# A change to a kernel

A Trainium2 kernel in Tile. Each change is traced through the code before it is run; then its result is given, and at the end why.

## The inputs

From the reference program:

~~~python
D_MODEL = 2048
BATCH = 1
SEQ = 256
DEPTH = 1
GDN_HEADS = 8
GDN_HEAD_DIM = 128
GDN_WIDTH = GDN_HEADS * GDN_HEAD_DIM
CONV_WIDTH = 4
GDN_CHUNK = 64
MOBA_HEADS = 8
MOBA_HEAD_DIM = 128
MOBA_WIDTH = MOBA_HEADS * MOBA_HEAD_DIM
MOBA_BLOCK = 256
MOBA_TOPK = 3
MOBA_QCHUNK = 128
NORM_EPS = 1e-6
NEG_INF = -1e30
SPLITS = (3 * GDN_WIDTH, GDN_WIDTH, GDN_HEADS, GDN_HEADS, 3 * MOBA_WIDTH, MOBA_WIDTH, D_MODEL, D_MODEL)
IN_WIDTH = 3 * GDN_WIDTH + GDN_WIDTH + 2 * GDN_HEADS + 3 * MOBA_WIDTH + MOBA_WIDTH + 2 * D_MODEL
kernel_name = "hybrid_gdn_moba_gated_merge"
_drawn_inputs = setup_inputs
def setup_inputs(seed: int = 0) -> dict:
    key = jax.random.key(seed)
    ks = jax.random.split(key, 12)
    f32 = jnp.float32
    x = jax.random.normal(ks[0], (BATCH, SEQ, D_MODEL), f32)
    pre_norm_w = 1.0 + 0.05 * jax.random.normal(ks[1], (DEPTH, D_MODEL), f32)
    w_in = jax.random.normal(ks[2], (DEPTH, D_MODEL, IN_WIDTH), f32) * (D_MODEL ** -0.5)
    conv_w = jax.random.normal(ks[3], (DEPTH, CONV_WIDTH, 3 * GDN_WIDTH), f32) * (CONV_WIDTH ** -0.5)
    a_log = jnp.log(jax.random.uniform(ks[4], (DEPTH, GDN_HEADS), f32, minval=1.0, maxval=16.0))
    dt = jnp.exp(jax.random.uniform(ks[5], (DEPTH, GDN_HEADS), f32, minval=np.log(1e-3), maxval=np.log(1e-1)))
    dt_bias = dt + jnp.log(-jnp.expm1(-dt))
    gdn_norm_w = 1.0 + 0.05 * jax.random.normal(ks[6], (DEPTH, GDN_HEAD_DIM), f32)
    w_branch_a = jax.random.normal(ks[7], (DEPTH, GDN_WIDTH, D_MODEL), f32) * (GDN_WIDTH ** -0.5)
    w_branch_b = jax.random.normal(ks[8], (DEPTH, MOBA_WIDTH, D_MODEL), f32) * (MOBA_WIDTH ** -0.5)
    w_out = jax.random.normal(ks[9], (DEPTH, D_MODEL, D_MODEL), f32) * (D_MODEL ** -0.5)
    post_norm_w = 1.0 + 0.05 * jax.random.normal(ks[10], (DEPTH, D_MODEL), f32)
    return {"x": x, "pre_norm_w": pre_norm_w, "w_in": w_in, "conv_w": conv_w, "a_log": a_log,
            "dt_bias": dt_bias, "gdn_norm_w": gdn_norm_w, "w_branch_a": w_branch_a,
            "w_branch_b": w_branch_b, "w_out": w_out, "post_norm_w": post_norm_w}
def setup_inputs(seed=0):
    import zlib
    import numpy as np
    out = dict(_drawn_inputs(seed))
    spreads = {}
    factors = {}
    for name, (base, spread) in spreads.items():
        noise = np.random.default_rng([zlib.crc32(name.encode()), seed]).standard_normal(out[name].shape)
        drawn = base * np.exp(spread * noise) if base else spread * noise
        out[name] = __import__('jax').numpy.asarray(drawn.astype(out[name].dtype))
    for name, factor in factors.items():
        out[name] = (out[name] * factor).astype(out[name].dtype)
    return out
~~~

## The kernel

This version passes the check below. Parts that the changes do not touch are left out, as marked.

~~~python
from contextlib import ExitStack
import concourse.bass as bass
import concourse.tile as tile
from concourse import mybir
from concourse.masks import make_identity
from concourse._compat import with_exitstack
F32 = mybir.dt.float32
F32R = mybir.dt.float32r
BF16 = mybir.dt.bfloat16
AF = mybir.ActivationFunctionType
ALU = mybir.AluOpType
AX = mybir.AxisListType
P = 128
EPS = 1e-6
NEG = -1e30
WARM = 2
WARM2 = 1
STATS = 1, 2, 4, 5
PG_WAIT = 3.5
PGT_WAIT = 0.5
D_WAIT = 7
SC_WAIT = 4
T_WAIT = (5, 4, 4, 4)
M_WAIT = 2
W_WAIT = 5
L_WAIT = 4.5
LC_WAIT = 5.5
INV = (0.6, 2)
SLOW = 8
V_WAIT = 8
SV_WAIT = 1
OS_WAIT = 3
# ... lines 33 to 36 left out
ORDER = (
    "q0 mv0 zg0 q1 kq2 kq3 zg1 v0 v1 v2 ga0 zm0 zm1 mv1 v3 mk0 mk1 mk2 mk3 ga1 ga2 ua0 ua1"
).split()
class Halves:
    def __init__(self, *halves):
        self.halves = halves
    def __getitem__(self, i):
        p, k, *rest = i
        n = self.halves[0].shape[1]
        first = k.start if isinstance(k, slice) else k
        o = first // n * n
        k = slice(k.start - o, k.stop - o) if isinstance(k, slice) else k - o
        return self.halves[first // n][(p, k, *rest)]
class Queue:
    def __init__(self):
        self.items = []
        self.wait = 0.0
    def add(self, gen):
        self.items.append(gen)
    def tick(self):
        self.wait -= 0.5
        while self.items and self.wait <= 1e-6:
            try:
                self.wait += next(self.items[0])
            except StopIteration:
                self.items.pop(0)
        if not self.items:
            self.wait = 0.0
    def drain(self):
        while self.items:
            self.tick()
# ... lines 68 to 83 left out
):
    nc = tc.nc
    B, S, D = x.shape
    NT = S // P
    KT = D // P
    H = a_log.shape[1]
    HD = gdn_norm_w.shape[1]
    GW = H * HD
    NTAP = conv_w.shape[1]
    assert B == 1 and NT == 2 and HD == P and H == 8
    xf = x.rearrange("b s d -> (b s) d")
    of = out.rearrange("b s d -> (b s) d")
# ... lines 96 to 99 left out
    CQ, CK, CV, CZ = 0, GW, 2 * GW, 3 * GW
    CMQ = 4 * GW + 2 * H
    CMK, CMV, CMZ = CMQ + GW, CMQ + 2 * GW, CMQ + 3 * GW
    CGA = CMQ + 4 * GW
    CGB = CGA + D
    cst = ctx.enter_context(tc.tile_pool(name="cst", bufs=1))
    big = ctx.enter_context(tc.tile_pool(name="big", bufs=1))
    wraw = ctx.enter_context(tc.tile_pool(name="wraw", bufs=3))
    wspl = ctx.enter_context(tc.tile_pool(name="wspl", bufs=3))
    wk = ctx.enter_context(tc.tile_pool(name="wk", bufs=2))
    dram = ctx.enter_context(tc.tile_pool(name="dram", bufs=1, space=bass.MemoryType.DRAM))
    early = ExitStack()
    wf = early.enter_context(tc.tile_pool(name="wf", bufs=8))
    acc = ctx.enter_context(tc.tile_pool(name="acc", bufs=4, space=bass.MemoryType.PSUM))
    aux = ctx.enter_context(tc.tile_pool(name="aux", bufs=4, space=bass.MemoryType.PSUM))
    def acc_tile(name):
        return acc.tile([P, 512], F32, tag="acc", name=name)
    def aux_tile(name):
        return aux.tile([P, 512], F32, tag="aux", name=name)
    gq, vq, mq = Queue(), Queue(), Queue()
    aq, bq = [Queue(), Queue()], [Queue(), Queue()]
    after = [0]
    extra = []
    held = []
    def tick():
        after[0] -= 0.5
        for q in (gq, vq, mq, *(() if held else aq + bq), *extra):
            q.tick()
    pin = tc.keep_in_program_order
    def mm(*args, **kwargs):
        return pin(nc.tensor.matmul(*args, **kwargs))
    def tr(*args):
        return pin(nc.tensor.transpose(*args))
    NCV = 3 * GW // P
    nba = 2 * H
    ZG = (0, 348, 696, GW + nba)
    ZW, ZBA = ZG[3] - ZG[2], GW - ZG[2]
    nrow = cst.tile([KT, P], F32, name="nrow")
    rawk = [big.tile([P, KT // 2, 512], F32, tag=f"g{i}", name=f"rawf_k{i}") for i in range(2)]
    ones = cst.tile([P, P], F32, name="ones")
# ... lines 140 to 149 left out
    prow = big.tile([P, P], F32, tag="ga", name="prow")
    xall = big.tile([P, NT, D], F32, tag="u1", name="x")
    xs = [xall[:, t, :] for t in range(NT)]
    for c in range(KT // 2):
        for t in range(NT):
            cs = slice(c * 256, (c + 1) * 256)
            nc.sync.dma_start(xs[t][:, cs], xf[t * P : (t + 1) * P, cs])
        for k in range(2 * c, 2 * c + 2):
            c0 = 0 if k else P
            nc.sync.dma_start(rawk[k // 8][:, k % 8, c0:], w_in[k * P : (k + 1) * P, CK + c0 : CK + 512])
    ident = cst.tile([P, P], F32, name="ident")
    make_identity(nc, ident)
    rstd = cst.tile([P, NT], F32, name="rstd")
    epst = cst.tile([P, 1], F32, name="epst")
    nc.vector.memset(epst, EPS)
    pin(nc.scalar.copy(rstd, epst.to_broadcast([P, NT])))
    nc.vector.memset(prow, 0.0)
    nc.sync.dma_start(prow[0 : NTAP * NCV, :], conv_w.rearrange("o t (m p) -> (o t m) p", p=P))
    nc.sync.dma_start(prow[NTAP * NCV : NTAP * NCV + 1, :], gdn_norm_w)
    adrow = cst.tile([1, nba], F32, name="adrow")
    nc.sync.dma_start(adrow[:, :H], a_log)
    nc.sync.dma_start(adrow[:, H:], dt_bias)
    mask_t = cst.tile([P, P], F32, name="mask_t")
    nc.gpsimd.memset(mask_t, 0.0)
    nc.gpsimd.affine_select(
        out=mask_t, in_=mask_t, compare_op=ALU.is_ge, fill=NEG, base=0, pattern=[[1, P]], channel_multiplier=-1
    )
    tri_u = cst.tile([P, P], F32, name="tri_u")
    nc.gpsimd.memset(tri_u, 1.0)
    nc.gpsimd.affine_select(
        out=tri_u, in_=tri_u, compare_op=ALU.is_ge, fill=0.0, base=0, pattern=[[1, P]], channel_multiplier=-1
    )
    mask_m = cst.tile([P, 2 * P], F32, name="mask_m")
    nc.gpsimd.memset(mask_m, 0.0)
    nc.gpsimd.affine_select(
        out=mask_m[:, P:],
        in_=mask_m[:, P:],
        compare_op=ALU.is_ge,
        fill=NEG,
        base=0,
        pattern=[[-1, P]],
        channel_multiplier=1,
    )
    xps = [cst.tile([P, NTAP - 1 + S], F32, name=f"xp_{i}") for i in range(3)]
    for xp in xps:
        nc.gpsimd.memset(xp[:, 0 : NTAP - 1], 0.0)
    xpi = [0]
    splits, fourth = [0], []
    def split(raw, shape, name):
        splits[0] += 1
        pool = fourth[0] if fourth and splits[0] % 4 == 0 else wspl
        hi = pool.tile(shape, F32R, tag="hi", name=f"hi_{name}")
        lo = pool.tile(shape, F32R, tag="lo", name=f"lo_{name}")
        nc.scalar.copy(hi, raw)
        nc.vector.tensor_tensor(lo, raw, hi.bitcast(F32), op=ALU.subtract)
        return hi, lo
    ncol = cst.tile([P, KT], F32, name="ncol")
    hT = Halves(*(big.tile([P, KT // 2, 2 * S], F32R, tag=f"hT{i}", name=f"hT_{i}") for i in range(2)))
    ssx = cst.tile([P, NT, 4], F32, name="ssx")
    def turn(c):
        pts = [aux_tile(f"hTp_{c}_{i}") for i in range(1 if c else 2)]
        pts = [pts[0][:, :S], pts[-1][:, S:]]
        for k in range(2):
            for t in range(NT):
                f = (2 * c + k) * P
                tr(pts[k][:, t * P : (t + 1) * P], xs[t][:, f : f + P], ident)
        return pts
    def turned(c, pt):
        hi = wspl.tile([P, 2, 512], F32R, tag="hi", name=f"hi_k0_{c}")
        lo = wspl.tile([P, 2, 512], F32R, tag="lo", name=f"lo_k0_{c}")
        for i in range(2):
# ... lines 221 to 237 left out
            )
            parts.append((hi[:, i], lo[:, i]))
    def stats(c):
        cs = slice(c * 512, (c + 1) * 512)
        for t in range(NT):
            j0 = wk.tile([P, 512], BF16, tag="jy", name=f"jx_{c}_{t}")
            if t == 0:
                pin(nc.scalar.activation(j0, xs[t][:, cs], AF.Square, accum_out=ssx[:, t, c : c + 1]))
            else:
                pin(
                    nc.vector.scalar_tensor_tensor(
                        j0, xs[t][:, cs], 1.0, xs[t][:, cs], op0=ALU.mult, op1=ALU.mult, accum_out=ssx[:, t, c : c + 1]
                    )
                )
    nrstd = cst.tile([P, NT], F32, name="nrstd")
    qscale = cst.tile([P, NT], F32, name="qscale")
    dgs = [wf.tile([P, P], F32, tag="f256", name=f"dg_{t}") for t in range(NT)]
    def root():
        pin(nc.scalar.activation(rstd, rstd, AF.Sqrt, bias=epst, scale=1.0 / D))
    def factors():
        pin(nc.vector.reciprocal(rstd, rstd))
        pin(nc.vector.tensor_scalar_mul(nrstd, rstd, -1.0))
        pin(nc.vector.tensor_scalar_mul(qscale, rstd, float(HD) ** -0.5))
        for t in range(NT):
            pin(nc.vector.tensor_scalar_mul(dgs[t], ident, rstd[:, t : t + 1]))
    parts = []
    def first_products(k, part):
        for m in range(4):
            ms, pt = slice(m * P, (m + 1) * P), pfirst[m]
            if (k, m) == (0, 0):
                if part == 0:
                    (h, l), x = (p[:, ms] for p in parts[0]), hT[:, 0, :]
                    mm(pt[:, :S], h, x[:, :S], start=False, stop=False)
                    mm(pt[:, :S], l, x[:, :S], start=False, stop=False)
                    mm(pt[:, S:], h, x[:, S:], start=False, stop=False)
            elif part == 0:
                mm(pt, parts[k][0][:, ms], hT[:, k, :], start=(k == 0), stop=False)
            else:
                mm(pt[:, :S], parts[k][1][:, ms], hT[:, k, :S], start=False, stop=(k == KT - 1))
    pnc = aux_tile("pnc")
    tr(pnc[:, :KT], nrow, ident[:KT, :KT])
    pin(nc.vector.tensor_copy(ncol, pnc[:, :KT]))
    pt = turn(0)
    for i in range(WARM2):
        mm(warm[:, :P], ones, ones, start=True, stop=True)
    turned(0, pt)
    for c in range(KT // 2):
        for i, part in ((0, 0), (0, 1), (1, 0), (1, 1)):
            if (i, part) == ((1, 0), (0, 1), (0, 0), (0, 1))[min(c, 3)] and 2 * c + 2 < KT:
                if c < 3 or c % 2:
                    pts = [turn(c + 1 + j) for j in range(1 if c < 3 else 2)]
                if c == STATS[-1] + 1:
                    factors()
                turned(c + 1, pts.pop(0))
                if c == STATS[-1]:
                    root()
            if (i, part) == (0, c < 2) and c in STATS:
                stats(STATS.index(c))
                if c == STATS[-1]:
                    pin(nc.vector.tensor_reduce(rstd, ssx, axis=AX.X, op=ALU.add))
            first_products(2 * c + i, part)
    rrow = cst.tile([P, S], F32, name="rrow")
    prr = aux_tile("prr")
    for t in range(NT):
        mm(prr[:, t * P : (t + 1) * P], ones, dgs[t], start=True, stop=True)
    nc.vector.tensor_copy(rrow, prr[:, :S])
    pcol = cst.tile([P, P], F32, name="pcol")
    pcp = aux_tile("pcp")
    tr(pcp[:, :P], prow, ident)
    mm(pcp[:, P : P + nba], ones[0:1, :], adrow, start=True, stop=True)
    nc.vector.tensor_copy(pcol, pcp[:, :P])
    nad = cst.tile([P, nba], F32, name="nad")
    nc.vector.tensor_copy(nad, pcp[:, P : P + nba])
    na, dtb = nad[:, :H], nad[:, H:]
    def proj_t(col, name):
        pts = [acc_tile(f"a_{name}_{m}") for m in range(2)]
        for kb in range(2):
            raw = wraw.tile([P, 8, 256], F32, tag="raw", name=f"raw_{name}_{kb}")
            nc.sync.dma_start(
                raw, w_in[kb * 1024 : (kb + 1) * 1024, col : col + 256].rearrange("(k p) c -> p k c", p=P)
            )
            for m in range(2):
                hi, lo = split(raw[:, :, m * P : (m + 1) * P], [P, 8, P], f"{name}_{kb}_{m}")
                for kk in range(8):
                    k = kb * 8 + kk
                    mm(pts[m], hi[:, kk, :], hT[:, k, :], start=(k == 0), stop=False)
                    mm(pts[m][:, :S], lo[:, kk, :], hT[:, k, :S], start=False, stop=(k == KT - 1))
                    if kk % 4 == 3:
                        tick()
        return pts
    def proj_n(w, col, stat, nk, name, width=512, bank=acc_tile):
        pts = [bank(f"a_{name}_{t}")[:, :width] for t in range(NT)]
        for kb in range(nk // 4):
            raw = wraw.tile([P, 4, width], F32, tag="raw", name=f"raw_{name}_{kb}")
            nc.sync.dma_start(raw, w[kb * 512 : (kb + 1) * 512, col : col + width].rearrange("(k p) c -> p k c", p=P))
            for u in range(2):
                hi, lo = split(raw[:, 2 * u : 2 * u + 2, :], [P, 2, width], f"{name}_{kb}_{u}")
                for kk in range(2):
                    k = kb * 4 + u * 2 + kk
                    for t in range(NT):
                        sh = stat[:, k, t * P : (t + 1) * P]
                        sl = stat[:, k, S + t * P : S + (t + 1) * P]
                        mm(pts[t], sh, hi[:, kk, :], start=(k == 0), stop=False)
                        mm(pts[t], sh, lo[:, kk, :], start=False, stop=False)
                        mm(pts[t], sl, hi[:, kk, :], start=False, stop=(k == nk - 1))
                    tick()
        return pts
    beta = cst.tile([P, NT, H], F32, name="beta")
    gcol = cst.tile([P, NT, H], F32, name="gcol")
    gx = cst.tile([P, H], F32, name="gx")
    dec = big.tile([P, H, 3 * P], F32, tag="u1", name="dec")
    late = []
    decaying = [True]
    def decays():
        pbt = [pt[:, ZBA:ZW] for pt in pzg]
        zz = cst.tile([P, NT, H], F32, name="zz")
        sp = cst.tile([P, NT, H], F32, name="sp")
        for t in range(NT):
            pa_ = pbt[t][:, H:]
            pin(nc.vector.scalar_tensor_tensor(zz[:, t, :], pa_, rstd[:, t : t + 1], dtb, op0=ALU.mult, op1=ALU.add))
        for t in range(NT):
            pb_ = pbt[t][:, :H]
            pin(nc.scalar.activation(beta[:, t, :], pb_, AF.Exp, scale=nrstd[:, t : t + 1]))
        pin(nc.scalar.activation(sp, zz, AF.Abs))
        pin(nc.scalar.activation(sp, sp, AF.Exp, scale=-1.0))
        pin(nc.scalar.activation(na, na, AF.Exp))
        pin(nc.scalar.activation(sp, sp, AF.Ln, bias=ones[:, 0:1]))
        pin(nc.vector.scalar_tensor_tensor(sp, zz, 0.0, sp, op0=ALU.max, op1=ALU.add))
        pin(
            nc.vector.scalar_tensor_tensor(
                sp, sp, -1.0, na.unsqueeze(1).to_broadcast([P, NT, H]), op0=ALU.mult, op1=ALU.mult
            )
        )
        nc.vector.tensor_scalar_add(beta, beta, 1.0)
        nc.vector.reciprocal(beta, beta)
        yield 0.5
        for f in late:
            f()
        yield PG_WAIT
        pg = aux_tile("pg")
        mm(pg[:, 0:nba], tri_u, sp, start=True, stop=True)
        mm(pg[:, nba : nba + H], ones, sp[:, 0, :], start=True, stop=True)
        nc.vector.tensor_copy(gcol, pg[:, 0:nba].rearrange("p (t h) -> p t h", t=NT))
        nc.vector.tensor_tensor(gx, pg[:, nba : nba + H], gcol[:, 0, :], op=ALU.subtract)
        yield PGT_WAIT
        pgt = aux_tile("pgt")
        tr(pgt[0:nba, :P], gcol.rearrange("p t h -> p (t h)"), ident)
        grs = cst.tile([nba, P], F32, name="grs")
        nc.vector.tensor_copy(grs, pgt[0:nba, :P])
        g_d = dram.tile([nba, P], F32, name="g_d")
        nc.gpsimd.dma_start(g_d, grs)
        grow = big.tile([P, NT, H, P], F32, tag="z0", name="grow")
        nc.gpsimd.dma_start(
            grow.rearrange("p t h n -> p (t h n)"),
            g_d.rearrange("a n -> (a n)").unsqueeze(0).broadcast_to([P, nba * P]),
        )
        yield D_WAIT
        for h in range(0, H, 2):
            for h_ in (h, h + 1):
                for t in range(NT):
                    pin(
                        nc.vector.scalar_tensor_tensor(
                            dec[:, h_, 2 * t * P : (2 * t + 1) * P],
                            grow[:, t, h_, :],
                            gcol[:, t, h_ : h_ + 1],
                            mask_t,
                            op0=ALU.subtract,
                            op1=ALU.add,
                        )
                    )
            nc.vector.tensor_tensor(
                dec[:, h : h + 2, P : 2 * P],
                grow[:, 1, h : h + 2, :],
                gx[:, h : h + 2].unsqueeze(2).to_broadcast([P, 2, P]),
                op=ALU.add,
            )
            yield 1
        for h in range(0, H, 2):
            pin(nc.scalar.activation(dec[:, h : h + 2, :], dec[:, h : h + 2, :], AF.Exp))
            if h + 2 < H:
                yield 1
        decaying.pop()
    def halves(pt, name):
        y = wf.tile([P, S], F32, tag="f256", name=f"y_{name}")
        nc.scalar.copy(y, pt[:, S:])
        nc.vector.tensor_tensor(y, pt[:, :S], y, op=ALU.add)
        return y
    def conv_silu(y, m, late=None):
        xp = xps[xpi[0] % 3]
        xpi[0] += 1
        nc.vector.tensor_tensor(xp[:, NTAP - 1 :], y, rrow, op=ALU.mult)
        nc.scalar.activation(y, xp[:, 0:S], AF.Copy, scale=pcol[:, m : m + 1])
        for j in range(1, NTAP):
            nc.vector.scalar_tensor_tensor(
                y, xp[:, j : j + S], pcol[:, j * NCV + m : j * NCV + m + 1], y, op0=ALU.mult, op1=ALU.add
            )
        if late is None:
            nc.scalar.activation(y, y, AF.Silu)
        else:
            late.append(lambda: pin(nc.scalar.activation(y, y, AF.Silu)))
    HG = H // 2
    gsl, gvt = [], []
    for g in range(2):
        gt = big.tile([P, HG * 6 * P + NT * HG * P], F32, tag=f"g{g}", name=f"gdn_{g}")
        gsl.append(gt[:, : HG * 6 * P].rearrange("p (h n) -> p h n", h=HG))
        gvt.append(gt[:, HG * 6 * P :].rearrange("p (t h e) -> p t h e", t=NT, h=HG))
    def sl(h):
        return gsl[h // HG][:, h % HG, :]
    def vt(t, h):
        return gvt[h // HG][:, t, h % HG, :]
    nrm = cst.tile([P, 2, NT, H], F32, name="nrm")
    ssk, ssq = nrm[:, 0], nrm[:, 1]
    cj = cst.tile([P, NT, H], F32, name="cj")
    sk = cst.tile([P, NT, H], F32, name="sk")
    ssoo = cst.tile([P, NT, H], F32, name="ssoo")
    fo = cst.tile([P, NT, H], F32, name="fo")
    l_d = dram.tile([4, H, 64, 64], F32, name="l_d")
    t_d = dram.tile([4, H, 64, 64], F32, name="t_d")
    sc_left = [H]
    def score_pair(h, kT, qT):
        kqs = []
        for m in range(2):
            kq = big.tile([P, 2, 2 * S], F32R, tag=("tt", "tw")[m], name=f"kq_{h + m}")
            for i, y in enumerate((kT[m], qT[m])):
                nc.scalar.copy(kq[:, i, :S], y)
                nc.vector.tensor_tensor(kq[:, i, S:], y, kq[:, i, :S].bitcast(F32), op=ALU.subtract)
            kqs.append(kq)
        yield SC_WAIT
        pq = aux_tile(f"qt_{h}")
        for m in range(2):
            for t in range(NT):
                i = 2 * m + t
                tr(pq[:, i * P : (i + 1) * P], qT[m][:, t * P : (t + 1) * P], ident)
        for m in range(2):
            for t in range(NT):
                i = 2 * m + t
                jq = wk.tile([P, P], BF16, tag="jq", name=f"jq_{h + m}_{t}")
                nc.scalar.activation(
                    jq, pq[:, i * P : (i + 1) * P], AF.Square, accum_out=ssq[:, t, h + m : h + m + 1]
                )
            yield from scores(h + m, kqs[m])
        for b in range(4):
            t, p_ = b // 2, b % 2
            c0 = t * 4 * P + p_ * 64
            nc.gpsimd.dma_start(
                l_d[b, h : h + 2].rearrange("h j i -> j h i"),
                gsl[h // HG][p_ * 64 : p_ * 64 + 64, h % HG : h % HG + 2, c0 : c0 + 64],
            )
    def scores(h, kq):
        p1 = aux_tile(f"s1_{h}")
        p2 = aux_tile(f"s2_{h}")
        for t, pt in enumerate((p1.rearrange("p (a n) -> p a n", a=2), p2[:, :S].rearrange("p (a n) -> p a n", a=2))):
            for i, (a, b) in enumerate(((0, 0), (0, S), (S, 0))):
                mm(pt, kq[:, 0, a + t * P : a + (t + 1) * P], kq[:, :, b + t * P : b + S], start=(i == 0), stop=(i == 2))
        yield 0.5
        jk = wk.tile([P, P], BF16, tag="jk", name=f"jk_{h}")
        nc.vector.scalar_tensor_tensor(
            jk, p1[:, :P], 1.0, ident, op0=ALU.mult, op1=ALU.mult, accum_out=ssk[:, 0, h : h + 1]
        )
        nc.vector.scalar_tensor_tensor(
            jk, p2[:, :P], 1.0, ident, op0=ALU.mult, op1=ALU.mult, accum_out=ssk[:, 1, h : h + 1]
        )
        c_ = cj[:, :, h : h + 1]
        nc.vector.tensor_scalar_add(c_, ssk[:, :, h : h + 1], EPS)
        nc.vector.reciprocal(c_, c_)
        nc.vector.tensor_tensor(c_, c_, beta[:, :, h : h + 1], op=ALU.mult)
        nc.vector.scalar_tensor_tensor(
            sl(h)[:, 0 : 4 * P].rearrange("p (a n) -> p a n", a=2),
            p1.rearrange("p (a n) -> p a n", a=2),
            cj[:, 0, h : h + 1],
            dec[:, h, 0 : 2 * P].unsqueeze(1).to_broadcast([P, 2, 2 * P]),
            op0=ALU.mult,
            op1=ALU.mult,
        )
        nc.vector.scalar_tensor_tensor(
            sl(h)[:, 4 * P :].rearrange("p (a n) -> p a n", a=2),
            p2[:, : 2 * P].rearrange("p (a n) -> p a n", a=2),
            cj[:, 1, h : h + 1],
            dec[:, h, 2 * P :].unsqueeze(1).to_broadcast([P, 2, P]),
            op0=ALU.mult,
            op1=ALU.mult,
        )
        sc_left[0] -= 1
        if not sc_left[0]:
            nc.scalar.activation(sk, ssk, AF.Sqrt, bias=epst)
        yield 1
    def lazily(make):
        made = []
        def get():
            if not made:
                made.append(make())
            return made[0]
        return get
    def zm_tile():
        assert not decaying
        return big.tile([P, NT, GW], F32, tag="z0", name="zm")
    z_tiles = {
        "zg": lazily(lambda: big.tile([P, NT, GW], F32, tag="z2", name="zg")),
        "zm": lazily(zm_tile),
    }
    zg, zm = z_tiles["zg"], z_tiles["zm"]
    def silu_out(n, c0, c1, pts):
        for t in range(NT):
            pin(
                nc.scalar.activation(
                    z_tiles[n]()[:, t, c0:c1], pts[t][:, : c1 - c0], AF.Silu, scale=rstd[:, t : t + 1]
                )
            )
    def silu_gate(n, c):
        c0, c1 = (ZG[c], ZG[c + 1]) if n == "zg" else (c * 512, (c + 1) * 512)
        silu_out(n, c0, c1, proj_n(w_in, {"zg": CZ, "zm": CMZ}[n] + c0, hT, KT, f"{n}{c}", c1 - c0))
    kTs = [[] for _ in range(H // 2)]
    def keys(p):
        pk = proj_t(CK + 2 * p * P, f"k{2 * p}")
        kTs[p] += [halves(pk[m], f"k{2 * p + m}") for m in range(2)]
        for m in range(2):
            conv_silu(kTs[p][m], H + 2 * p + m)
    def queries(p):
        h = 2 * p
        pq = proj_t(CQ + h * P, f"q{h}")
        qTs = [halves(pq[m], f"q{h + m}") for m in range(2)]
        for m in range(2):
            conv_silu(qTs[m], h + m)
        gq.add(score_pair(h, kTs[p], qTs))
        if p == H // 2 - 1:
            gq.add(inverse())
            gq.add(solve())
    inv = []
    def inverse():
        lc = big.tile([P, 64, 64], F32, tag="u1", name="lc")
        tv = big.tile([P, 16, 64], F32, tag="tv", name="tv")
        tw = big.tile([P, 16, 64], F32, tag="tw", name="tw")
        nc.gpsimd.memset(tv, 1.0)
        for g in range(4):
            nc.gpsimd.affine_select(
                out=tv[32 * g : 32 * g + 32],
                in_=tv[32 * g : 32 * g + 32],
                compare_op=ALU.is_equal,
                fill=0.0,
                base=g,
                pattern=[[4, 16], [-1, 64]],
                channel_multiplier=0,
            )
        rows = [slice(16 * r, 16 * r + 16) for r in range(4)]
        yield 0.5
        for js in rows:
            nc.gpsimd.dma_start(lc[0:32, js], l_d.rearrange("b h j i -> (b h) j i")[:, js])
        def copy(r, g):
            pin(nc.scalar.copy(lc[32 * g : 32 * g + 32, rows[r]], lc[0:32, rows[r]]))
        yield LC_WAIT
        for g in range(1, 4):
            copy(0, g)
        for j in range(63):
            if j < 48 and j % 16 in (4, 7, 10):
                copy(j // 16 + 1, (j % 16 - 1) // 3)
            n, r = j // 4 + 1, 63 - j
            pin(
                nc.vector.tensor_tensor(
                    tw[:, :n, :r],
                    lc[:, j : j + 1, j + 1 :].to_broadcast([P, n, r]),
                    tv[:, :n, j : j + 1].to_broadcast([P, n, r]),
                    op=ALU.mult,
                )
            )
            pin(nc.vector.tensor_tensor(tv[:, :n, j + 1 :], tv[:, :n, j + 1 :], tw[:, :n, :r], op=ALU.subtract))
            yield INV[after[0] > 0]
        for g in range(4):
            nc.gpsimd.dma_start(
                t_d.rearrange("b h (c g) i -> g (b h) c i", g=4)[g], tv[32 * g : 32 * g + 32]
            )
        for t, tag in enumerate(("tt", "tw")):
            tl = big.tile([P, H, P], F32, tag=tag, name=f"inv_{t}")
            inv.append(tl)
            nc.gpsimd.memset(tl[64:P, :, 0:64], 0.0)
            for p_ in range(2):
                ps = slice(p_ * 64, p_ * 64 + 64)
                nc.gpsimd.dma_start(tl[ps, :, ps], t_d[2 * t + p_].rearrange("h c i -> c h i"))
        yield L_WAIT
        lo_, hi_ = slice(0, 64), slice(64, 128)
        tmp = big.tile([P, NT, H, 64], F32, tag="tv", name="tmp")
        def blocks(name):
            pts = [aux_tile(f"{name}_{t}") for t in range(NT)]
            return [pt.rearrange("p (h c) -> p h c", h=H) for pt in pts]
        pb = blocks("tl")
        for t in range(NT):
            for h in range(H):
                tr(pb[t][lo_, h, :], inv[t][lo_, h, 0:64], ident[lo_, lo_])
            nc.scalar.copy(tmp[lo_, t], pb[t][lo_])
        yield SV_WAIT
        pb = blocks("ltl")
        for t in range(NT):
            for h in range(H):
                mm(pb[t][hi_, h, :], sl(h)[lo_, t * 4 * P + 64 : t * 4 * P + 128], tmp[lo_, t, h], start=True, stop=True)
            nc.scalar.copy(tmp[hi_, t], pb[t][hi_])
        yield SV_WAIT
        pb = blocks("tlt")
        for t in range(NT):
            for h in range(H):
                mm(pb[t][lo_, h, :], tmp[hi_, t, h], inv[t][hi_, h, 64:128], start=True, stop=True)
            nc.vector.tensor_scalar_mul(inv[t][lo_, :, 64:128], pb[t][lo_], -1.0)
        yield SV_WAIT
    def v_tok(h, vTs):
        yield V_WAIT
        while sc_left[0]:
            yield 1
        pv = aux_tile(f"vt_{h}")
        for t in range(NT):
            for m in range(2):
                i = 2 * t + m
                tr(pv[:, i * P : (i + 1) * P], vTs[m][:, t * P : (t + 1) * P], ident)
        nc.vector.tensor_tensor(
            gvt[h // HG][:, :, h % HG : h % HG + 2, :],
            pv.rearrange("p (t m e) -> p t m e", t=NT, m=2),
            sk[:, :, h : h + 2].unsqueeze(3).to_broadcast([P, NT, 2, P]),
            op=ALU.mult,
        )
    v_left = [H // 2]
    def values(p):
        h = 2 * p
        pv_ = proj_t(CV + h * P, f"v{h}")
        vTs = [halves(pv_[m], f"v{h + m}") for m in range(2)]
        for m in range(2):
            conv_silu(vTs[m], 2 * H + h + m)
        vq.add(v_tok(h, vTs))
        v_left[0] -= 1
        after[0] = SLOW
    ga_ = big.tile([P, D // 512, NT, 512], F32, tag="ga", name="ga")
    def ga(c, t):
        return ga_[:, c, t, :]
    def free_tile(shape, dtype, tag, name):
        gq.drain()
        return big.tile(shape, dtype, tag=tag, name=name)
    gb_tile = lazily(lambda: free_tile([P, D // 512, NT, 512], F32, "g1", "gb"))
    obs = []
    def ob_tile():
        while not obs:
            gq.tick()
        return obs[0]
    def gate_place(n, c, t):
        return ga(c, t) if n == "ga" else gb_tile()[:, c, t, :]
    def sigmoid_gate(n, col, c):
        pts = proj_n(w_in, col + c * 512, hT, KT, f"{n}{c}")
        for t in range(NT):
            nc.scalar.activation(gate_place(n, c, t), pts[t], AF.Sigmoid, scale=rstd[:, t : t + 1])
# ... lines 682 to 684 left out
    sq = Queue()
    extra.append(sq)
    def block(w, c, h, x):
        return w[h * 512 : (h + 1) * 512, (c + x) * 512 : (c + x + 1) * 512].rearrange("(k p) c -> p k c", p=P)
    def fetch(tq, w, c, order):
        for i in order:
            nc.gpsimd.dma_start(tq[i], block(w, c, *((0, 0), (1, 1), (0, 1))[i]))
    def weight_sums(tq, w, c, wait):
        yield wait
        for o, a in ((0, 2), (1, 0)):
            for u in range(2):
                us = slice(2 * u, 2 * u + 2)
                pin(nc.vector.tensor_tensor(tq[o][:, us], tq[o][:, us], tq[a][:, us], op=ALU.add))
                yield 1
            if o == 0:
                nc.gpsimd.dma_start(tq[2], block(w, c, 1, 1), accum_op=ALU.add)
        formed.append(True)
    def prepare(tq, w, c, order):
        fetch(tq, w, c, order)
        formed.clear()
        sq.add(weight_sums(tq, w, c, T_WAIT[len(tqs)]))
        tqs.append(tq)
    def product(a, raw, banks, first, name):
        for u in range(2):
            hi, lo = split(raw[:, 2 * u : 2 * u + 2, :], [P, 2, 512], f"{name}_{u}")
            for kk in range(2):
                k = 2 * u + kk
                for (ah, al), pt, new in zip(a, banks, first):
                    mm(pt, ah[:, k], hi[:, kk, :], start=(new and k == 0), stop=False, skip_group_check=True)
                    mm(pt, ah[:, k], lo[:, kk, :], start=False, stop=False, skip_group_check=True)
                    mm(pt, al[:, k], hi[:, kk, :], start=False, stop=(k == 3), skip_group_check=True)
                tick()
    def quarters(x):
        def quarter(t, h):
            ks = slice(4 * h, 4 * h + 4)
            return x[:, ks, t * P : (t + 1) * P], x[:, ks, S + t * P : S + (t + 1) * P]
        return quarter
    def load(w, h, c, name):
        raw = wraw.tile([P, 4, 512], F32, tag="raw", name=f"raw_{name}{c}_{h}")
        nc.sync.dma_start(raw, w[h * 512 : (h + 1) * 512, c * 512 : (c + 1) * 512].rearrange("(k p) c -> p k c", p=P))
        return raw
    def seven(quarter, s_, tq, w, c, banks, name, fill=lambda i: None, done=lambda b: None):
        c11, c12, c21, c22 = banks
        s5 = tq[0][:, 0]
        product([quarter(0, 0)], load(w, 0, c, name), [c21], [True], f"{name}p1")
        fill(0)
        while not (formed and s_):
            for q in (dq, sq, iq, wq, mq):
# ... lines 733 to 736 left out
        dq.add(steps(lambda: nc.scalar.copy(s5, c12), lambda: nc.vector.tensor_tensor(c12, s5, c21, op=ALU.subtract)))
        nc.gpsimd.dma_start(tq[1], block(w, c, 1, 0), accum_op=ALU.add)
        fill(1)
        dq.drain()
        product([quarter(0, 1)], load(w, 1, c, name), [c11], [False], f"{name}p2")
        product([s_[2]], tq[2], [c21], [False], f"{name}p7")
        dq.add(steps(lambda: nc.vector.tensor_tensor(c22, s5, c21, op=ALU.subtract), lambda: done(c11)))
        fill(2)
        product([s_[3]], load(w, 1, c + 1, name), [c12], [False], f"{name}p3")
        dq.drain()
        dq.add(steps(lambda: done(c12), lambda: done(c22)))
        fill(3)
        product([quarter(1, 1)], tq[1], [c21], [False], f"{name}p4")
        dq.add(later(lambda: done(c21)))
    dq = Queue()
    extra.append(dq)
    def steps(*fs):
        for f in fs:
            yield 0.5
            f()
    def later(f):
        yield 1
        f()
    def branch_pair(i):
# ... lines 761 to 764 left out
        if not fourth:
# ... lines 766 to 768 left out
            fourth.append(ctx.enter_context(tc.tile_pool(name="wx", bufs=1)))
        c11, c12, c21, c22 = (acc_tile(f"a_ua{c}_{n}") for n in ("11", "12", "21", "22"))
        place = {id(c11): (c, 0), id(c12): (c + 1, 0), id(c21): (c, 1), id(c22): (c + 1, 1)}
        def done(b):
            cc, t = place[id(b)]
            nc.vector.tensor_tensor(ga(cc, t), ga(cc, t), b, op=ALU.mult)
        gate = gate_beside(*(("ga", 3, CGA), ("gb", 0, CGB))[i])
        def beside(j):
            if j == 3:
                if i == 0:
                    z = [z_tile(k, "ua2") for k in range(3)]
                    prepare(z, wa, 2, (0, 1, 2))
                else:
                    gb23 = gb_tile()[:, 2:4].rearrange("p c t n -> p (c t) n")
                    prepare((gb23, z_tile(0, "ub"), z_tile(2, "ub")), wb, 0, (0, 2, 1))
            gate(j)
        seven(quarters(oaT[0]), oas, tqs[-1], wa, c, (c11, c12, c21, c22), f"ua{c}", fill=beside, done=done)
        if i == 1:
            iq.add(input_sums())
    def gate_beside(n, g, col):
        quarter = quarters(hT)
        pts = [aux_tile(f"a_{n}{g}_{t}") for t in range(NT)]
        def gate(h):
            raw = load(w_in[:, col : col + D], h, g, n)
            product([quarter(0, h), quarter(1, h)], raw, pts, [h == 0] * 2, f"{n}{g}_{h}")
            if h == 3:
                for t in range(NT):
                    nc.scalar.activation(gate_place(n, g, t), pts[t], AF.Sigmoid, scale=rstd[:, t : t + 1])
        return gate
    def z_tile(i, name):
        return big.tile([P, 4, 512], F32, tag=f"z{i}", name=f"tq_{name}_{i}")
    iq = Queue()
    extra.append(iq)
    ob_sums = []
    def sum_tiles(name):
        tls = [big.tile([P, 2, 4, P], F32R, tag=tg, name=f"{name}_{tg}") for tg in ("tt", "tw", "tv")]
        last = [wk.tile([P, 4, P], F32R, tag="s", name=f"{name}4_{p}") for p in ("hi", "lo")]
        return [tl[:, 0] for tl in tls] + last[:1], [tl[:, 1] for tl in tls] + last[1:]
    def input_sums():
        hi, lo = sum_tiles("obs")
        l = big.tile([P, 4, 4, P], F32, tag="z1", name="obs_f")
        l = [l[:, i] for i in range(4)]
        quarter = quarters(obs[0])
        def whole(o, t, h):
            a, b = (x.bitcast(F32) for x in quarter(t, h))
            nc.vector.tensor_tensor(l[o], a, b, op=ALU.add)
        def less(o, a, b):
            nc.vector.tensor_tensor(l[o], l[a], l[b], op=ALU.subtract)
        def part(i):
            nc.scalar.copy(hi[i], l[i])
            nc.vector.tensor_tensor(lo[i], l[i], hi[i].bitcast(F32), op=ALU.subtract)
# ... lines 820 to 839 left out
    def solve():
        oT = big.tile([P, H, 2 * S], F32R, tag="u1", name="oaT")
        oaT[0] = oT
        def step(t, which):
            for g in range(2):
                ps = aux_tile(f"sv_{t}_{which}_{g}")
                p3 = ps.rearrange("p (h e) -> p h e", e=P)
                for hh in range(4):
                    h = g * 4 + hh
                    o_ = slice(hh * P, (hh + 1) * P)
                    w = inv[t][:, h, :] if which == 0 else sl(h)[:, P : 2 * P]
                    mm(ps[:, o_], w, vt(0 if which else t, h), start=True, stop=True)
# ... lines 852 to 855 left out
        def normed(t, oz):
            pso = [aux_tile(f"so_{t}_{g}") for g in range(2)]
            for g, ps in enumerate(pso):
                for hh in range(4):
                    h = g * 4 + hh
                    o_ = slice(hh * P, (hh + 1) * P)
                    if t == 0:
                        mm(ps[:, o_], sl(h)[:, 2 * P : 3 * P], vt(0, h), start=True, stop=True)
# ... lines 864 to 866 left out
            for g, ps in enumerate(pso):
                for hh in range(4):
                    h = g * 4 + hh
                    jq = wk.tile([P, P], BF16, tag="jq", name=f"jo_{t}_{h}")
# ... lines 871 to 895 left out
        def halved(hi, lo, p3):
            nc.scalar.activation(hi, p3, AF.Copy, scale=gn)
            nc.vector.scalar_tensor_tensor(lo, p3, gn, hi.bitcast(F32), op0=ALU.mult, op1=ALU.subtract)
        def turned_outputs(ozs):
# ... lines 900 to 906 left out
            for t in (1, 0):
                for g in range(2):
                    ks = slice(4 * g, 4 * g + 4)
                    halved(oT[:, ks, t * P : (t + 1) * P], oT[:, ks, S + t * P : S + (t + 1) * P], a[t, g])
                yield 1
            oa_f = big.tile([P, 2, 4, P], F32, tag="tv", name="oa_f")
# ... lines 913 to 923 left out
            for i, o, tag in ((0, (1, 1), "tt"), (1, (0, 0), "tw"), (3, (0, 1), None), (2, (1, 0), "tv")):
                if tag:
                    tl = big.tile([P, 2, 4, P], F32R, tag=tag, name=f"oas_{i}")
                    sums[i] = tl[:, 0], tl[:, 1]
                else:
                    sums[i] = [wk.tile([P, 4, P], F32R, tag="s", name=f"oas_{i}_{n}") for n in ("hi", "lo")]
# ... lines 930 to 937 left out
        ozs = [big.tile([P, 2, HG, P], F32, tag=tg, name=f"oz_{t}") for t, tg in enumerate(("tv", "tw"))]
        for t in range(NT):
            yield from normed(t, ozs[t])
        obs.append(big.tile([P, H, 2 * S], F32R, tag="g0", name="obT"))
        tg = big.tile([P, 2, 4, 512], F32, tag="g1", name="tq_g")
        tz = big.tile([P, 4, 512], F32, tag="z2", name="tq_z")
# ... lines 944 to 946 left out
        while attended[0] < H:
            yield 0.5
        held.append(True)
        yield from turned_outputs(ozs)
        held.pop()
    mv = big.tile([P, NT, GW], F32, tag="z1", name="mv")
    def attention_values(c):
        pts = proj_n(w_in, CMV + c * 512, hT, KT, f"mv{c}")
        for t in range(NT):
            nc.scalar.activation(mv[:, t, c * 512 : (c + 1) * 512], pts[t], AF.Copy, scale=rstd[:, t : t + 1])
    attended = [0]
    def attend(h, qT, kT):
# ... lines 959 to 962 left out
        s = wk.tile([P, 3 * P], F32, tag="s", name=f"s_{h}")
        mx = wk.tile([P, 2], F32, tag="mx", name=f"mx_{h}")
        sm = wk.tile([P, 2], F32, tag="sm", name=f"sm_{h}")
        nc.vector.scalar_tensor_tensor(s[:, 0:P], ps[:, 0:P], qscale[:, 0:1], mask_m[:, P:], op0=ALU.mult, op1=ALU.add)
        nc.vector.scalar_tensor_tensor(s[:, P:], ps[:, P : 3 * P], qscale[:, 1:2], mask_m, op0=ALU.mult, op1=ALU.add)
        nc.vector.tensor_reduce(mx[:, 0:1], s[:, 0:P], axis=AX.X, op=ALU.max, negate=True)
        nc.vector.tensor_reduce(mx[:, 1:2], s[:, P:], axis=AX.X, op=ALU.max, negate=True)
        nc.scalar.activation(s[:, 0:P], s[:, 0:P], AF.Exp, bias=mx[:, 0:1], accum_out=sm[:, 0:1])
        nc.scalar.activation(s[:, P:], s[:, P:], AF.Exp, bias=mx[:, 1:2], accum_out=sm[:, 1:2])
        nc.vector.reciprocal(sm, sm)
        yield A_WAIT2
# ... lines 974 to 976 left out
        pT = wk.tile([P, 3 * P], F32, tag="pT", name=f"pT_{h}")
# ... lines 978 to 980 left out
        po = aux_tile(f"po_{h}")
        hc = slice(h * P, (h + 1) * P)
        mm(po[:, 0:P], pT[:, 0:P], mv[:, 0, hc], start=True, stop=True)
        mm(po[:, P : 2 * P], pT[:, P : 2 * P], mv[:, 0, hc], start=True, stop=False)
# ... lines 985 to 989 left out
    def turned_attention(h):
        yield A_WAIT4
        while not obs:
            yield 0.5
        pt = aux_tile(f"pt_{h}")
        for t in range(NT):
            tr(pt[:, t * P : (t + 1) * P], zm()[:, t, h * P : (h + 1) * P], ident)
        obT = obs[0]
        nc.scalar.copy(obT[:, h, :S], pt[:, :S])
        nc.vector.tensor_tensor(obT[:, h, S:], pt[:, :S], obT[:, h, :S].bitcast(F32), op=ALU.subtract)
        yield 0.5
    def attention(p):
        h = 2 * p
        pq = proj_t(CMQ + h * P, f"mq{h}")
        qTs = [halves(pq[m], f"mq{h + m}") for m in range(2)]
        pk = proj_t(CMK + h * P, f"mk{h}")
        kTs = [halves(pk[m], f"mk{h + m}") for m in range(2)]
        for m in range(2):
            nc.vector.tensor_tensor(kTs[m], kTs[m], rrow, op=ALU.mult)
        for m in range(2):
            aq[m].add(attend(h + m, qTs[m], kTs[m]))
    merged = []
    wq = Queue()
    extra.append(wq)
    def weighted(c, pb, wait=1):
        yield wait
        for t in range(NT):
            nc.vector.tensor_tensor(gb_tile()[:, c, t, :], gb_tile()[:, c, t, :], pb[t], op=ALU.mult)
            yield 0.5
        for t in range(NT):
            nc.vector.tensor_tensor(ga(c, t), ga(c, t), gb_tile()[:, c, t, :], op=ALU.add)
            yield 0.5
        merged.append(c)
    def branch(c):
        wq.add(weighted(c, proj_n(wb, c * 512, ob_tile(), H, f"ub{c}"), W_WAIT))
    for m in range(4):
        kTs[m // 2].append(halves(pfirst[m], f"k{m}"))
    pzg = proj_n(w_in, CZ + ZG[2], hT, KT, "zg2", ZW, aux_tile)
    late.append(lambda: silu_out("zg", ZG[2], GW, pzg))
    gq.add(decays())
    for m in range(4):
# ... lines 1031 to 1050 left out
    def ready(cond):
        while not cond():
            for q in (dq, sq, iq, wq, mq):
                q.tick()
# ... lines 1055 to 1057 left out
    def weighted_half(b):
        i = next(i for i in range(4) if bb[i] is b)
        c, t = i % 2, i // 2
        nc.vector.tensor_tensor(gb_tile()[:, c, t, :], gb_tile()[:, c, t, :], b, op=ALU.mult)
        nc.vector.tensor_tensor(ga(c, t), ga(c, t), gb_tile()[:, c, t, :], op=ALU.add)
        ready_halves.append(c)
        if ready_halves.count(c) == 2:
            merged.append(c)
    ob = quarters(ob_tile())
    seven(ob, ob_sums, tqs[-1], wb, 0, bb, "ub", fill=gate_beside("gb", 2, CGB), done=weighted_half)
    prepare([z_tile(i, "y") for i in (1, 0, 2)], wo, 0, (0, 2, 1))
    mT = [big.tile([P, KT // 2, 2 * S], F32R, tag="u1", name="mT_0")]
    SH, SL = sum_tiles("sum")
    def freed(i):
        return gb_tile()[:, i // 2, i % 2, :]
    sf = [freed(i).rearrange("p (k n) -> p k n", n=P) for i in range(4)]
    y_sums, turned_blocks = [], []
    def merge(c):
# ... lines 1076 to 1079 left out
        for t in range(NT):
            pt = aux_tile(f"mt_{c}_{t}")
            for q in range(4):
                tr(pt[:, q * P : (q + 1) * P], ga(c, t)[:, q * P : (q + 1) * P], ident)
            p3s.append(pt.rearrange("p (k n) -> p k n", n=P))
        for t, p3 in enumerate(p3s):
            ks = slice(4 * (c % 2), 4 * (c % 2) + 4)
            hi = mT[c // 2][:, ks, t * P : (t + 1) * P]
            lo = mT[c // 2][:, ks, S + t * P : S + (t + 1) * P]
# ... lines 1089 to 1092 left out
            yield 0.5
        turned_blocks.append(c)
        if c == 1:
            nc.vector.tensor_tensor(sf[2], sf[1], p3s[1], op=ALU.subtract)
# ... lines 1097 to 1111 left out
    root = wk.tile([P, 1], F32, tag="rstd", name="root")
# ... lines 1113 to 1115 left out
    mT.append(big.tile([P, KT // 2, 2 * S], F32R, tag="hT0", name="mT_1"))
# ... lines 1117 to 1120 left out
    def beside_first(i):
        if i < 2:
            product([ob(0, i), ob(1, i)], load(wb, i, 3, "ub"), pb, [i == 0] * 2, f"ub3_{i}")
        if i == 1:
            wq.add(weighted(3, pb))
            mq.add(merge(3))
            spare = big.tile([P, 2, 4, 512], F32, tag="hT1", name="tq_y2")
            ga01 = ga_[:, 0:2].rearrange("p c t n -> p (c t) n")
            tq_next.extend((spare[:, 0], ga01, spare[:, 1]))
            fetch(tq_next, wo, 2, (0, 2, 1))
    tq_next = []
    seven(first_half, y_sums, tqs[-1], wo, 0, banks, "y", fill=beside_first)
    postw = big.tile([P, D], F32, tag="z2", name="postw")
    nc.gpsimd.dma_start(postw, post_norm_w.broadcast_to([P, D]))
    yw = [big.tile([P, D], F32, tag=f"z{1 - t}", name=f"yw_{t}") for t in range(NT)]
    ssy = [cst.tile([P, 4], F32, name=f"ssy_{t}") for t in range(NT)]
    def weigh(c, t, pt, i=None, c0=0, width=512):
        jy = wk.tile([P, 512], BF16, tag="jy", name=f"jy_{c}_{t}_{c0}")[:, :width]
        cs = slice(c * 512 + c0, c * 512 + c0 + width)
        i = c if i is None else i
        pin(nc.scalar.activation(jy, pt, AF.Square, accum_out=ssy[t][:, i : i + 1]))
        pin(nc.vector.tensor_tensor(yw[t][:, cs], pt, postw[:, cs], op=ALU.mult))
    def so_far(t, first=None):
        rb = wk.tile([P, 2], F32, tag="mx", name=f"rb_{t}_{first is None}")[:, 0:1]
        if first is None:
            pin(nc.vector.tensor_reduce(rb, ssy[t][:, 0:3], axis=AX.X, op=ALU.add))
            pin(nc.vector.tensor_scalar(rb, rb, 1.0 / D, EPS, op0=ALU.mult, op1=ALU.add))
        else:
            pin(nc.vector.scalar_tensor_tensor(rb, ssy[t][:, 0:1], 1.0 / D, first, op0=ALU.mult, op1=ALU.add))
        return rb
    def finish(t, rb):
        rs = wk.tile([P, 1], F32, tag="rstd", name=f"rs_{t}")
# ... lines 1153 to 1155 left out
        for i, (c0, c1) in enumerate(((0, 128), (128, 640), (640, 1216), (1216, 1792), (1792, D))):
            cs = slice(c0, c1)
            pin(
                nc.vector.scalar_tensor_tensor(
# ... lines 1160 to 1162 left out
            if t == 1 or i in (2, 4):
                cs = slice(begin, c1)
                begin = c1
                (nc.scalar if t == 1 and i % 2 else nc.sync).dma_start(of[t * P : (t + 1) * P, cs], yw[t][:, cs])
    def rest(c, h, pts):
        product([second_half(t, h) for t in range(NT)], load(wo, 2 + h, c, "y"), pts, [False, False], f"y{c}_{h}")
    parts = []
    def last_parts(kb):
        raw = load(wo, kb, 3, "y")
        tl = big.tile([P, 2, 2, 2, 512], F32R, tag=("g0", "hT1")[kb - 2], name=f"keep_{kb}")
        for u in range(2):
            hi, lo = tl[:, u, 0], tl[:, u, 1]
            pin(nc.scalar.copy(hi, raw[:, 2 * u : 2 * u + 2, :]))
            pin(nc.vector.tensor_tensor(lo, raw[:, 2 * u : 2 * u + 2, :], hi.bitcast(F32), op=ALU.subtract))
            parts.append((hi, lo))
    ready(lambda: 3 in turned_blocks)
    formed.clear()
# ... lines 1180 to 1182 left out
    def beside_second(i):
        if i == 0:
            rest(0, 1, (banks[0], banks[2]))
        elif i < 3:
            rest(1, i - 1, (banks[1], banks[3]))
        else:
            last_parts(2)
        if i == 1:
            for t in range(NT):
                weigh(0, t, banks[2 * t])
    rest(0, 0, (banks[0], banks[2]))
    seven(first_half, y_sums, tq_next, wo, 2, (c11, c12, c21, c22), "y", fill=beside_second)
    hx = big.tile([P, NT, D], F32, tag="u1", name="hx")
    for t in range(NT):
# ... lines 1197 to 1205 left out
    def last(t, pt, c0, width):
        for k in range(8):
            hi, lo = (x[:, k % 2, c0 : c0 + width] for x in parts[k // 2])
            sh, sl_ = (x[:, k % 4] for x in second_half(t, k // 4))
            mm(pt, sh, hi, start=False, stop=False, skip_group_check=True)
            mm(pt, sh, lo, start=False, stop=False, skip_group_check=True)
            mm(pt, sl_, hi, start=False, stop=(k == 7), skip_group_check=True)
# ... lines 1213 to 1223 left out
_INS = ["x", "pre_norm_w", "w_in", "conv_w", "a_log", "dt_bias", "gdn_norm_w", "w_branch_a", "w_branch_b", "w_out", "post_norm_w"]
_OUTS = [((1, 256, 2048), "float32")]
def kernel(**inputs):
# ... lines 1227 to 1233 left out
    for name in _INS:
        a = _np.ascontiguousarray(inputs[name])
        arrays[f"in_{name}_dram"] = a
        args.append(nc.dram_tensor(f"in_{name}_dram", a.shape, _mybir.dt.from_np(a.dtype), kind="ExternalInput").ap())
    for i, (shape, dtype) in enumerate(_OUTS):
        dt = _mybir.dt.from_np(_np.dtype(dtype))
        args.append(nc.dram_tensor(f"out_{i}_dram", shape, dt, kind="ExternalOutput").ap())
# ... lines 1241 to 1246 left out
~~~

## The check

Each version is built for the chip and then run in the instruction-level simulator with its race detector on. The run must end, and the outputs must be finite and agree with the reference within bounds. A version can fail by a data race, a semaphore race, a deadlock, NaN or inf, wrong values, a read of memory that it has not written, or a refusal by the build. The simulator fills memory that was never written with NaN and refuses most reads of bytes that still belong to an earlier tile. Tile gives a tile its slot at its first write; tiles of one tag take their slots in the order in which the code first writes them, while other ready work may be reordered; a deadlock over slots is found when the kernel is built.

## Change 1, to the kernel above

~~~diff
--- before.py
+++ after.py
@@ -412,6 +412,7 @@
                 op=ALU.add,
             )
             yield 1
+        pin(nc.vector.memset(tw[:, 0, 0:1], 1.0))
         for h in range(0, H, 2):
             pin(nc.scalar.activation(dec[:, h : h + 2, :], dec[:, h : h + 2, :], AF.Exp))
             if h + 2 < H:
@@ -563,15 +564,14 @@
             gq.add(inverse())
             gq.add(solve())
     inv = []
+    tv = big.tile([P, 16, 64], F32, tag="tv", name="tv")
+    tw = big.tile([P, 16, 64], F32, tag="tw", name="tw")
     def inverse():
         lc = big.tile([P, 64, 64], F32, tag="u1", name="lc")
-        tv = big.tile([P, 16, 64], F32, tag="tv", name="tv")
-        tw = big.tile([P, 16, 64], F32, tag="tw", name="tw")
-        nc.gpsimd.memset(tv, 1.0)
         for g in range(4):
             nc.gpsimd.affine_select(
                 out=tv[32 * g : 32 * g + 32],
-                in_=tv[32 * g : 32 * g + 32],
+                in_=tw[32 * g : 32 * g + 32, 0:1, 0:1].to_broadcast([32, 16, 64]),
                 compare_op=ALU.is_equal,
                 fill=0.0,
                 base=g,
~~~

### Trace

1. The diff, hunk by hunk.
 - Hunk 1, in `decays()`: adds `pin(nc.vector.memset(tw[:, 0, 0:1], 1.0))` between the two loops over `dec`. It touches one fp32 per partition of `tw`, pool `big`, tag "tw", one slot.
 - Hunk 2: the `tv` and `tw` tile() calls move from `inverse()` to the enclosing function. The shapes [P, 16, 64] and the tags are kept.
 - Hunk 2 also drops `nc.gpsimd.memset(tv, 1.0)`. The four `affine_select` now read `tw[32g:32g+32, 0:1, 0:1]` broadcast to [32, 16, 64].

2. Names. `decays()` is a generator closed over the enclosing function. `gq.add(decays())` comes after the new `tv`/`tw` lines, so `tw` is bound before the body runs. `inverse()` no longer assigns either name, so both resolve to the outer tiles. No printed line rebinds them.

3. Operands. The memset writes a [128, 1] fp32 SBUF region on VectorE, which is legal. Each `affine_select` is on GpSimd with SBUF input and output starting at partition 0, 32, 64 or 96. The input is [32, 1, 1] repeated with step 0, and input and output name the same partitions. Neither touches PSUM. Nothing printed forbids a step-0 input.

4. Values. Does the select still build the same `tv`? It keeps the input where `g + 4c - i == 0` and fills 0.0 elsewhere. Every kept element is 1.0 from `tw[:, 0, 0]`, and the four selects cover all of `tv`. The result equals the old one. The write of `tw[:, :n, :r]` at j = 0 overwrites element 0 on VectorE after GpSimd has read it; both are accesses to one tile, so Tile orders them. The values would be right if the program ran.

5. Space. The tag "tw" is sized by its largest tile. `kq` is 2 * 512 * 4 = 4096 bytes per partition and `tw` is 16 * 64 * 4 = 4096 bytes. The slot does not grow. `tv` stays at 4096 bytes.

6. Who else holds tag "tw", and in what order? Before the change the printed first writes were: `kq_1`, `kq_3`, `kq_5`, `kq_7` in `score_pair` (`tag=("tt", "tw")[m]`, m = 1), then `tw` in the j = 0 trip of `inverse()`, then `inv_1`, and later `oz_1` and others. `big` has `bufs=1`, so each takes the slot only after the previous tile's last access.

7. Where does the new first write fall? `Queue.tick` runs only `self.items[0]` until it raises StopIteration. `decays()` enters `gq` right after `pzg`, ahead of every `score_pair`, which `queries(p)` adds. The memset is emitted before `decays()` ends with `decaying.pop()`, so before `nc.scalar.copy(kq[:, i, :S], y)` of `kq_1`. The outer `tw` is therefore the earlier holder, ahead of all four `kq` tiles.

8. When is `tw` released? Its accessors are the memset, the four selects, and the 63 pairs in `inverse()`: j = 0 with n = 1, r = 63; j = 31 with n = 8, r = 32; j = 62 with n = 16, r = 1. The last is the subtraction at j = 62 reading `tw[:, :16, :1]`. The release depends on all accessors.

9. Can j = 0 run while `kq_1` waits? It reads `lc`, which is filled by `nc.gpsimd.dma_start(lc[0:32, js], l_d...)`. `l_d[b, h:h+2]` is written at the end of `score_pair` from `gsl[...]`, which `scores(h + m, kqs[m])` forms from `p1` and `p2`. For h = 1 those are matmuls on `kq_1`. So the chain is: `kq_1` waits for the slot of `tw`; `tw` waits for its last reader at j = 62; that waits for `lc`, then `l_d`, then the scores of head 1, then `kq_1`. The cycle closes on itself.

10. Could reordering break it? Other ready work may move, but tiles of one tag are first written in code order, and the edges through `l_d` and `lc` are data edges. Putting `kq_1` before the memset is not allowed. No second slot exists.

11. The same question for `tv`: its first write is still the `affine_select` in `inverse()`, so the outer tile() call alone changes nothing. Printed users `tmp`, `oz_0` and `oa_f` come later. This one closes.

12. Left-out parts of `solve`, `normed` and `turned_outputs` sit after `inverse()` in `gq` and cannot remove the cycle.

13. Weighing: the hoisted `tv` and the broadcast select are harmless. The early memset makes `tw` hold the single "tw" slot across all score pairs whose results it needs. That is certain on every schedule and should be met when the slots are assigned at build, before any value is computed. The forecast is a deadlock.

Verdict before the run: it deadlocks (chance of passing: 3 in 100).

### Result

The version deadlocked.

~~~text
DeadlockException: Deadlock detected!
Tile tq_y2_6178 (needed by I-6179, InstDMACopy from kernel.py::691) is waiting for a slot of tag 'hT1' of pool 'big' (bufs=1); all of that tag's slots are held by hT_1_167.
Tile tq_z_4079 (needed by I-4081, InstDMACopy from kernel.py::691) is waiting for a slot of tag 'z2' of pool 'big' (bufs=1); all of that tag's slots are held by zg_681.
Tile tq_ua2_1_4904 (needed by I-4907, InstDMACopy from kernel.py::691) is waiting for a slot of tag 'z1' of pool 'big' (bufs=1); all of that tag's slots are held by mv_480.
Tile kq_1_1075 (needed by I-1076, InstTensorCopy from kernel.py::463) is waiting for a slot of tag 'tw' of pool 'big' (bufs=1); all of that tag's slots are held by tw_478.
Tile hi_k4_1_1_1333 (needed by I-1335, InstTensorCopy from kernel.py::203) is waiting for a slot of tag 'hi' of pool 'wspl' (bufs=3); all of that tag's slots are held by hi_k4_0_0_1249, hi_k4_0_1_1277, hi_k4_1_0_1313.
Tile raw_k6_0_1522 (needed by I-1523, InstDMACopy from kernel.py::316) is waiting for a slot of tag 'raw' of pool 'wraw' (bufs=3); all of that tag's slots are held by raw_k4_1_1311, raw_q4_0_1373, raw_q4_1_1440.
If the tiles on a line above must be live at the same time, raise bufs= for their tag or give some of them another tag.
  line 1241, in kernel: with _tile.TileContext(nc) as tc:
~~~

## Trying a fix

Step 9 found this fault, resting on steps 6 and 7: the message's kq_1_1075, at I-1076, waits for tag 'tw' of pool 'big' (bufs=1), held by tw_478. The added memset in decays() took it. The other lines queue behind that. The seed must come after kq_7.

~~~diff
--- before.py
+++ after.py
@@ -413,5 +413,4 @@
             )
             yield 1
-        pin(nc.vector.memset(tw[:, 0, 0:1], 1.0))
         for h in range(0, H, 2):
             pin(nc.scalar.activation(dec[:, h : h + 2, :], dec[:, h : h + 2, :], AF.Exp))
@@ -569,4 +568,5 @@
     def inverse():
         lc = big.tile([P, 64, 64], F32, tag="u1", name="lc")
+        pin(nc.vector.memset(tw[:, 0, 0:1], 1.0))
         for g in range(4):
             nc.gpsimd.affine_select(
~~~

inverse() follows every score_pair in gq, so tw takes its slot only after the last access of kq_7, and every wait points back in program order. The small seed, the broadcast selects and the hoisted tiles stay, and no byte is added. The risk is the twice-repeated single-element input of affine_select, which the failed build may not have carried as far as execution. The j = 0 product overwrites the seed only after the four selects, since Tile orders those accesses. Chance of passing: 90 in 100.

The patched version passed the check.

The pass confirms that seeding `tw` inside `inverse()` ends the slot cycle; the patched version was not run on a chip. It cures the fault but gives up the early seed in `decays()`. "The seed must come after kq_7" is too strong: a separate small tile, in `cst` for instance, could hold it earlier. "The other lines queue behind that" is a guess for lines whose accesses are partly left out. The hoist was not tested alone.

## Why change 1 failed

The rule is Tile's: a slot is taken at the first write and kept until all accessors are done, so in a pool of one slot no tile may wait for a result that a later tile of its tag has to supply. The check's statement gives the first half, and the message shows holder and waiter. Before the change, the first write of `tw` inside `inverse()`, behind every score pair in `gq`, protected these lines.

On a chip. The build stops while the instructions are being ordered, so no program exists and nothing reaches a chip.

The trace in hindsight. The forecast was right, and by the right cause. Steps 7 and 9 decided it, and both hold, as do the counts in steps 5 and 8.

Step 11 is false in its words "its first write is still the `affine_select`": before the change the first write of `tv` was `nc.gpsimd.memset(tv, 1.0)`, which the change removes. Its conclusion stands, since both writes sit in `inverse()`.

Step 3 left open the step-0 input of `affine_select`; the patched version keeps that same broadcast input and passes the check.

To carry over. When a change moves a tile's first write earlier in a pool with `bufs=1`, list the other tiles of that tag first written between the new place and the tile's last access, and check whether any access of the moved tile needs, directly or through other tiles, any of their results.
